# Modulated hybrid block: convolution, pooling and SSD branches, then gated FFN

A Trainium2 kernel in Tile, and a series of changes to it. Each change is traced through the code, then its result is given.

The kernel computes a modulation vector `mod_l`, normalises and modulates the input, and projects it through the units of `win` into convolution, pooling, SSD and gate branches. For most projections TensorE works on operands split into F32R pairs (`hi`, `lo`) with three matmuls per product, while ScalarE and VectorE split weights, evacuate PSUM and run the elementwise work. Results of the branches are spilled to DRAM tiles (`ud`, `zd`, `yd`, `gat`, `mrg`), reloaded, merged and projected by `wso` and `wout`, and a gated FFN with `wgu` and `wdn` follows. Columns 16 and up of `mod_l` are filled one at a time by `ada`, which multiplies a row block of `wada` by `silb[0]` and sums it on VectorE. Tagged slots and tracked dependencies between tiles order the engines and the DMA queues.

## The inputs

The reference program's inputs, by name, type and shape:

~~~text
x: float32 [1, 512, 1024]
c: float32 [1, 1024]
ctx: float32 [1, 256, 1024]
c_ctx: float32 [1024]
w_ada: float32 [1, 1024, 6144]
b_ada: float32 [1, 6144]
norm1_g: float32 [1, 1024]
norm2_g: float32 [1, 1024]
w_in: float32 [1, 1024, 7968]
ssd_conv_w: float32 [1, 5, 1536]
ssd_conv_b: float32 [1, 1536]
ssd_a_log: float32 [1, 2, 16]
ssd_dt_bias: float32 [1, 2, 16]
ssd_d: float32 [1, 16]
ssd_norm_g: float32 [1, 1024]
ssd_w_out: float32 [1, 1024, 1024]
cv_dw_w: float32 [1, 31, 768]
cv_dw_b: float32 [1, 768]
cv_ln_g: float32 [1, 768]
cv_ln_b: float32 [1, 768]
cv_w_out: float32 [1, 768, 1024]
pool_w: float32 [1, 4, 192, 256]
pool_scale: float32 [1, 1024]
w_out: float32 [1, 1024, 1024]
ffn_w_gate: float32 [1, 1024, 2816]
ffn_w_up: float32 [1, 1024, 2816]
ffn_w_down: float32 [1, 2816, 1024]
final_g: float32 [1024]
~~~

## The kernel

This version passes the check below. Parts that the changes do not touch are left out, as marked.

~~~python
from collections import deque
from contextlib import ExitStack, contextmanager
import concourse.bass as bass
import concourse.tile as tile
from concourse import mybir
from concourse._compat import with_exitstack
F32 = mybir.dt.float32
F32R = mybir.dt.float32r
AF = mybir.ActivationFunctionType
ALU = mybir.AluOpType
P = 128
T = 512
TC = 256
KT = 8
EPS = 1e-6
NFF = 22
PLAIN_HEAD = 3
PLAIN_TAIL = 1
NW = 8
NM = 3
GATES_BEFORE_LN = 5
WOUT_HALVED = 3
CONV_STEPS_EARLY = (30, 18)
CONV_STEPS_XBC = (0, 0, 0, 1, 1, 1, 2, 2, 2, 2, 2, 2)
TAILS_KEPT_XBC = (1, 1, 1, 1, 1, 0, 0, 0, 0, 0, 0, 0)
I_CV, I_PL, I_XBC, I_Z, I_G1, I_G0 = 0, 12, 26, 38, 46, 54
VEC_FIELDS = [
# ... lines 28 to 40 left out
VEC_OFF = {}
# ... lines 42 to 45 left out
NVEC = _o
@with_exitstack
def hybrid_block(ctx, tc, x, cx, cck, cc, wad, wada, vec, prm, cst, inv, win, wdt, wcv, wpl, wso, wout, wgu, wdn, out):
    nc = tc.nc
    class Ordered:
        def __init__(self, engine):
            self.engine = engine
        def __getattr__(self, name):
            op = getattr(self.engine, name)
            return lambda *a, **k: tc.keep_in_program_order(op(*a, **k))
    V, S, PE = (Ordered(e) for e in (nc.vector, nc.scalar, nc.tensor))
    per = ctx.enter_context(tc.tile_pool(name="per", bufs=1))
    psum = ctx.enter_context(tc.tile_pool(name="psum", bufs=1, space=bass.MemoryType.PSUM))
    dram = ctx.enter_context(tc.tile_pool(name="dram", bufs=1, space=bass.MemoryType.DRAM))
    uid = [0]
    def nm(s):
        uid[0] += 1
        return f"{s}_{uid[0]}"
    def pt(pool, shape, tag, bufs, dt=F32):
        return pool.tile(shape, dt, tag=tag, name=nm(tag), bufs=bufs)
    def mmp():
        return pt(psum, [P, T], "mm", 3)
    def psp():
        return pt(psum, [P, T], "ps", 4)
    def tmp():
        return pt(per, [P, T], "tmp", 4)
    vec_t = per.tile([P, NVEC], F32, tag="vec", name="vec_t")
    def vc(field, i, n=1):
        o = VEC_OFF[field] + i
        return vec_t[:, o : o + n]
    ident = per.tile([P, P], F32, tag="ident", name="ident")
    inv_t = per.tile([P, 6, 8], F32, tag="inv", name="inv_t")
    prm_t = per.tile([P, 80], F32, tag="prm", name="prm_t")
    junk = per.tile([P, 1], F32, tag="junk", name="junk")
    mean = per.tile([P, P], F32, tag="mean", name="mean")
    V.memset(mean, 1.0 / 1024)
    eps_t = per.tile([P, 1], F32, tag="eps", name="eps_t")
    V.memset(eps_t, EPS)
    mod_l = per.tile([P, 48], F32, tag="modl", name="mod_l")
    mod_c = per.tile([P, 16], F32, tag="modc", name="mod_c")
    m1_l = per.tile([P, 8], F32, tag="m1l", name="m1_l")
    m1_c = per.tile([P, 8], F32, tag="m1c", name="m1_c")
    m2_l = per.tile([P, 8], F32, tag="m2l", name="m2_l")
    neg = per.tile([P, 22], F32, tag="neg", name="neg")
    lng_n, ssg_n, fin_n = neg[:, 0:6], neg[:, 6:14], neg[:, 14:22]
    def load_raw(src, n):
        raw = pt(per, [P, 1024], "wr", 3)
        nc.sync.dma_start(raw[:, :n], src)
        return raw
    def load_unit(src, n=1024, urgent=True):
        raw = load_raw(src, n)
        hi = pt(per, [P, 1024], "whi", 3, F32R)
        lo = pt(per, [P, 1024], "wlo", 3, F32R)
        with tc.high_priority():
            S.copy(hi[:, :n], raw[:, :n])
            if urgent:
                V.tensor_tensor(lo[:, :n], raw[:, :n], hi[:, :n], ALU.subtract)
        if not urgent:
            V.tensor_tensor(lo[:, :n], raw[:, :n], hi[:, :n], ALU.subtract)
        return hi, lo
    def split(dst_hi, dst_lo, src):
        S.copy(dst_hi, src)
        V.tensor_tensor(dst_lo, src, dst_hi, ALU.subtract)
    def mm3(o, w, col, rhs, first, last):
        hi, lo = w
        rh, rl = rhs
        PE.matmul(o, hi[:, col : col + P], rh, start=first, stop=False)
        PE.matmul(o, hi[:, col : col + P], rl, start=False, stop=False)
        PE.matmul(o, lo[:, col : col + P], rh, start=False, stop=last)
    def rnorm(ms, n, r, k=1.0, alloc=tmp):
        y0 = alloc()[:, :n]
        S.activation(y0, ms, AF.Abs_reciprocal_sqrt, bias=eps_t, scale=k)
        a = alloc()[:, :n]
        V.tensor_tensor(a, y0, y0, ALU.mult)
        V.scalar_tensor_tensor(a, ms, EPS / k, a, ALU.add, ALU.mult)
        V.scalar_tensor_tensor(r, a, 3.0 / k, y0, ALU.subtract, ALU.mult)
    def sq_acc(acc, src, first, n, q=None):
        if first:
            S.activation(acc[:, :n], src, AF.Square)
        else:
            q = (tmp() if q is None else q)[:, :n]
            S.activation(q, src, AF.Square)
            V.tensor_tensor(acc[:, :n], acc[:, :n], q, ALU.add)
    ph1 = ExitStack()
    f1 = ph1.enter_context(tc.tile_pool(name="f1", bufs=1))
    def slot_a(dt=F32):
        return pt(f1, [P, 2, T], "A", 3, dt)
    def slot_w(dt=F32, shape=None):
        return pt(f1, shape or [P, T], "W", NW, dt)
    def slot_m(dt=F32, shape=None):
        return pt(f1, shape or [P, T], "M", NM, dt)
    def slot_h(shape, dt=F32):
        return pt(f1, shape, "H", 2, dt)
    def slot_c(dt=F32):
        return pt(f1, [P, 1024], "C5", 4, dt)
    def slot_x(shape):
        return pt(per, shape, "X", 1)
# ... lines 143 to 145 left out
    cck_t = per.tile([P, 48], F32, tag="cck", name="cck_t")
    cct = per.tile([P, KT, 32], F32, tag="cct", name="cct")
# ... lines 148 to 151 left out
    def norm_sum(tiles, n):
        acc = pt(per, [P, T], "sum", 1)
        for t, xt in enumerate(tiles):
            sq_acc(acc, xt, t == 0, n)
        ms = psp()[:, :n]
        PE.matmul(ms, mean, acc[:, :n], start=True, stop=True)
        r = acc[:, :n]
        rnorm(ms, n, r)
        return r
    def make_h(xt, r, m1, s1, hi, lo):
        V.scalar_tensor_tensor(xt, xt, m1, r, ALU.mult, ALU.mult)
        S.activation(xt, xt, AF.Identity, bias=s1)
        split(hi, lo, xt)
    xraw = slot_x([P, 2, KT, 256])
    raws = {}
    def ada_load(i):
        raws[i] = xraw[:, i // 2 % 2] if i % 2 == 0 else slot_h([P, KT, 256])
        nc.sync.dma_start(raws[i], wad[i])
    def first_load(u):
        pre.append((load_raw(win[u], 1024), mmp()))
    keep_warm = pt(psum, [P, 4, P], "y", 1)
    def warm(n):
        for i in range(n):
            PE.matmul(keep_warm[:, i % 4, :], mean, mean, start=True, stop=True)
    def ada_mm(i):
        raw = raws[i]
        o = psp()[:, 0:256]
        for k in range(KT):
            g = slice(32 * (k % 4), 32 * (k % 4) + 32)
            PE.matmul(o[g, :], cct[:, k, :], raw[:, k, :], start=k < 4, stop=k >= 4)
        sb = slot_m()[:, 0:256]
        S.copy(sb, o)
        return sb
    def ada_out(i, sb):
        tp = psp()
        for q in range(2):
            PE.matmul(tp[:, 2 * q : 2 * q + 2], sb[:, q * P : (q + 1) * P], sel[:, 0:2], start=True, stop=True)
        t3 = tp[:, 0:4].rearrange("p (q c) -> p q c", c=2)
        bi = 8 * (1 - i % 2) + i // 2 * 2
        V.tensor_tensor(mod_l[:, bi : bi + 2], t3[:, :, 0], vc("b_ada", bi, 2), ALU.add)
        nc.vector.tensor_tensor(mod_c[:, bi : bi + 2], t3[:, :, 1], vc("b_ada", bi, 2), ALU.add)
        if i % 2 == 0:
            hs = slice(i, i + 2)
            V.scalar_tensor_tensor(m1_l[:, hs], mod_l[:, bi : bi + 2], 1.0, vc("norm1_g", i, 2), ALU.add, ALU.mult)
            V.tensor_scalar(m1_l[:, hs], m1_l[:, hs], -0.5, None, ALU.mult)
    def first(us, ks):
        for u in us:
            for k in ks:
                mm3(pre[u][1], pre[u][0], k * P, hh[k], k == 0, k == KT - 1)
    def first_split(u):
        hi, lo = pt(per, [P, 1024], "whi", 3, F32R), pt(per, [P, 1024], "wlo", 3, F32R)
        split(hi, lo, pre[u][0])
        pre[u] = (hi, lo), pre[u][1]
    def h_scale(*ts):
        for t in ts:
            V.scalar_tensor_tensor(xs[t], xs[t], m1_l[:, t : t + 1], r, ALU.mult, ALU.mult)
    def h_shift(*ts):
        for t in ts:
            s1 = mod_l[:, t : t + 1]
            S.activation(hh[t][0], xs[t], AF.Identity, bias=s1)
        for t in ts:
            s1 = mod_l[:, t : t + 1]
            V.scalar_tensor_tensor(hh[t][1], xs[t], s1, hh[t][0], ALU.add, ALU.subtract)
    def h_full(*ts):
        for t in ts:
            S.activation(xs[t], xs[t], AF.Identity, bias=mod_l[:, t : t + 1])
    def dt_mm(ks, o, h):
        for k in ks:
            g = slice(32 * (k % 4), 32 * (k % 4) + 32)
            hk = h[k] if isinstance(h, list) else h[:, k, :]
            PE.matmul(o[g, :], wdt_t[:, 32 * k : 32 * k + 32], hk, start=k < 4, stop=k >= 4)
# ... lines 223 to 287 left out
    V, S, PE = nc.vector, nc.scalar, nc.tensor
    pre = [o for _, o in pre]
    V.scalar_tensor_tensor(m1_c, mod_c[:, 8:16], 1.0, vc("norm1_g", 0, 8), ALU.add, ALU.mult)
    V.tensor_scalar(m1_c, m1_c, -0.5, None, ALU.mult)
    nc.sync.dma_start(ident, cst[:, 0, :])
    V.tensor_scalar(lng_n, vc("ln_g", 0, 6), -2.0 / 3, None, ALU.mult)
    V.tensor_scalar(ssg_n, vc("ssd_g", 0, 8), -1.0, None, ALU.mult)
    V.tensor_scalar(fin_n, vc("final_g", 0, 8), -0.5, None, ALU.mult)
    nc.sync.dma_start(inv_t, inv)
    nc.sync.dma_start(prm_t, prm)
    def drain(gen):
        for _ in gen:
            pass
    @contextmanager
    def later(n):
        keep = tc.cur_priority
        tc.cur_priority = keep + n
        yield
        tc.cur_priority = keep
    def win_tile(i, bank=mmp):
        if pre:
            return pre.pop(0)
        w = load_unit(win[i])
        o = bank()
        for k in range(KT):
            mm3(o, w, k * P, hh[k], k == 0, k == KT - 1)
        return o
    mrg = dram.tile([P, KT, 2, T], F32, name="mrg")
    gat = dram.tile([P, KT, 2, T], F32, name="gat")
    zd = dram.tile([P, KT, T], F32, name="zd")
    yd = dram.tile([P, KT, T], F32, name="yd")
    ud = dram.tile([P, 6, T], F32, name="ud")
    cumd = dram.tile([2, 4, 16, P], F32, name="cumd")
    def spill_tile(i, dst, silu):
        o = win_tile(i)
        sp = tmp()
        if silu:
            S.activation(sp, o, AF.Silu)
        else:
            S.copy(sp, o)
        nc.sync.dma_start(dst, sp)
    acc_cv = [slot_a() for _ in range(3)]
    def acv(j):
        return acc_cv[j // 2][:, j % 2, :]
    def conv31(j):
        pads, accs = [], []
        for e in range(2):
            i = 2 * j + e
            flat = pt(f1, [P, 711], "U", 2)
            pad = flat.rearrange("p (r w) -> p r w", w=79)
            nc.gpsimd.memset(pad[:, :, 0:15], 0.0)
            nc.sync.dma_start(pad[:, 0:8, 15:79], ud[:, i, :].rearrange("p (r w) -> p r w", w=64))
            def tap(k, flat=flat):
                return flat[:, k : k + 632].rearrange("p (r w) -> p r w", w=79)[:, :, 0:64]
            acc = acv(i).rearrange("p (r w) -> p r w", w=64)
            S.activation(acc, tap(0), AF.Identity, bias=vc("dw_b", i), scale=vc("dw_w", i * 31))
            pads.append(tap)
            accs.append(acc)
        for k in range(1, 31):
            for e in range(2):
                V.scalar_tensor_tensor(
                    accs[e], pads[e](k), vc("dw_w", (2 * j + e) * 31 + k), accs[e], ALU.mult, ALU.add
                )
            yield
    convs = deque()
    def conv_steps(n, ins=None):
        with ExitStack() as st:
            st.enter_context(later(100000))
            if ins is not None:
                st.enter_context(tc.issue_after(ins.ins))
            while n and convs:
                if next(convs[0], 0) == 0:
                    convs.popleft()
                else:
                    n -= 1
    def slot_u():
        return pt(f1, [P, 711], "U", 2)[:, 0:T]
    def cv_norm():
        mu = mmp()
        acc = pt(per, [P, T], "sum", 1)
        V.tensor_tensor(acc, acv(0), acv(1), ALU.add)
        for j in range(2, 6):
            V.tensor_tensor(acc, acc, acv(j), ALU.add)
        PE.matmul(mu, mean, acc, start=True, stop=True)
        for j in range(6):
            V.scalar_tensor_tensor(acv(j), mu, -4.0 / 3, acv(j), ALU.mult, ALU.add)
            sq_acc(acc, acv(j), j == 0, T, slot_u() if j else None)
        var = mu
        PE.matmul(var, mean, acc, start=True, stop=True)
        r = acc
        rnorm(var, T, r, 4.0 / 3, slot_u)
        for j in range(6):
            V.tensor_tensor(acv(j), acv(j), r, ALU.mult)
    def glu_pair(j):
        for i in (2 * j, 2 * j + 1):
            ob = win_tile(I_CV + 2 * i)
            sg = tmp()
            S.activation(sg, ob, AF.Sigmoid)
            oa = win_tile(I_CV + 2 * i + 1)
            V.tensor_tensor(sg, oa, sg, ALU.mult)
            nc.sync.dma_start(ud[:, i, :], sg)
        convs.append(conv31(j))
    xc = slot_x([P, 4, 1024])
    def pool_tile(i, o, res):
        pad = xc[:, 2 + i % 2, :].rearrange("p (r w) -> p r w", w=64)
        nc.gpsimd.memset(pad[:, 0:4, :], 0.0)
        nc.gpsimd.memset(pad[:, 12:16, :], 0.0)
        u = o.rearrange("p (r w) -> p r w", w=64)
        S.copy(pad[:, 4:12, :], u)
        u_sb = slot_m().rearrange("p (r w) -> p r w", w=64)
        S.copy(u_sb, u)
# ... lines 399 to 401 left out
        def shift_add(r0, r1, d):
            V.tensor_tensor(pad[:, r0:r1, :], pad[:, r0:r1, :], pad[:, r0 + d : r1 + d, :], ALU.add)
        def put(sl, src):
            n = sl.stop - sl.start
            V.tensor_tensor(d3[sl], src, inv_t[sl, i, :].unsqueeze(2).to_broadcast([n, 8, 64]), ALU.mult)
        full, low, high = slice(0, P), slice(0, 64), slice(64, P)
        if i == 0:
            shift_add(3, 11, 1)
            put(full, pad[:, 3:11, :])
        elif i == 1:
            shift_add(2, 12, 1)
            put(low, pad[low, 3:11, :])
            shift_add(2, 10, 2)
            put(high, pad[high, 2:10, :])
        elif i == 2:
            shift_add(2, 12, 1)
            shift_add(2, 10, 2)
            put(full, pad[:, 2:10, :])
        elif i == 5:
            shift_add(4, 8, 4)
            shift_add(4, 6, 2)
            shift_add(4, 5, 1)
            put(full, pad[:, 4:5, :].to_broadcast([P, 8, 64]))
        else:
            shift_add(0, 14, 1)
            shift_add(0, 12, 2)
            shift_add(0, 8, 4)
            if i == 3:
                put(full, pad[:, 0:8, :])
            else:
                put(low, pad[low, 0:8, :])
                put(high, pad[high, 4:5, :].to_broadcast([64, 8, 64]))
        V.tensor_tensor(d3, d3, u, ALU.subtract)
        p = slot_c(F32R)
        hi, lo = p[:, 0:T], p[:, T : 2 * T]
        split(hi, lo, dst)
        res.append((hi, lo))
    hc = []
    def ctx_norm():
        x3 = xc[:, 0:2, :].rearrange("p a (t n) -> p (a t) n", n=TC)
        nc.sync.dma_start(x3, cx)
        xs_c = [x3[:, t, :] for t in range(KT)]
        r = norm_sum(xs_c, TC)
        hq = [slot_h([P, 4, 2, TC], F32R) for _ in range(2)]
        for t in range(KT):
            h = hq[t // 4][:, t % 4]
            make_h(xs_c[t], r, m1_c[:, t : t + 1], mod_c[:, t : t + 1], h[:, 0, :], h[:, 1, :])
            hc.append((h[:, 0, :], h[:, 1, :]))
    def pool_all():
        plp, waiting = [], []
        def run_pooled():
            f, m, sg = waiting.pop(0)
            f(m, sg)
        for half in range(2):
            for i in range(3 * half, 3 * half + 3):
                pool_tile(i, win_tile(I_PL + 7 * half + i - 3 * half), plp)
                if waiting:
                    run_pooled()
            praw = load_raw(wpl[half], 1024)
            pw = []
            for e in range(2):
                hi, lo = slot_w(F32R), slot_w(F32R)
                split(hi, lo, praw[:, e * T : (e + 1) * T])
                pw.append((hi, lo))
            def pooled(m, sg, pw=pw):
                oy = psp()
                for q, kt in enumerate(((0, 1), (1, 2), (3, 4), (4, 5))[m // 2]):
                    col = q * 256 + (m % 2) * P
                    mm3(oy, pw[(m // 2) % 2], col, plp[kt], q == 0, q == 1)
                gp = tmp()
                V.scalar_tensor_tensor(gp, oy, vc("pool_s", m), sg, ALU.mult, ALU.mult)
                nc.sync.dma_start(mrg[:, m, 0, :], gp)
            for m in range(4 * half, 4 * half + 4):
                o = win_tile(I_PL + 7 * half + 3 + m - 4 * half)
                sg = tmp()
                S.activation(sg, o, AF.Sigmoid)
                waiting.append((pooled, m, sg))
                if len(waiting) > 1:
                    run_pooled()
        run_pooled()
# ... lines 482 to 485 left out
    dt_mm(range(8), dto, xs)
    dtr = slot_c()[:, 0:T]
    S.copy(dtr, dto)
    ctx_norm()
# ... lines 490 to 493 left out
    dts = f1.tile([P, 6, 32], F32, tag="dts", name="dts")
    dte = f1.tile([P, 14, 32], F32, tag="dte", name="dte")
    wdec = f1.tile([P, 6, 32], F32, tag="wdec", name="wdec")
# ... lines 497 to 505 left out
    sbias = f1.tile([P, 4, 32], F32, tag="sbias", name="sbias")
    msk = f1.tile([P, P], mybir.dt.int32, tag="msk", name="msk")
# ... lines 508 to 576 left out
    bt = f1.tile([P, 2, T], F32, tag="bt", name="bt")
    ct = f1.tile([P, 2, T], F32, tag="ct", name="ct")
    btok = f1.tile([P, 4, 2, P], F32, tag="btok", name="btok")
    btokc = slot_w(shape=[P, 2, 2, P])
    xtok = slot_x([P, 4, 1024])
    pinit = f1.tile([P, 2, 1024], F32, tag="pinit", name="pinit")
    mark = [V.tensor_copy(junk, eps_t)]
    def conv5(i, pad, n):
        a = slot_c()
        S.activation(a[:, 0:n], pad[:, 0:n], AF.Identity, bias=vc("conv_b", i), scale=vc("conv_w", i * 5))
        for k in range(1, 5):
            tap = V.scalar_tensor_tensor(
                a[:, 0:n], pad[:, k : n + k], vc("conv_w", i * 5 + k), a[:, 0:n], ALU.mult, ALU.add
            )
            mark.append(tap)
        return a
    def xbc_tail(i, pad):
        if i >= 10:
            a = conv5(i, pad, T)
            S.activation(ct[:, i - 10, :], a[:, 0:T], AF.Silu)
        elif i >= 8:
            g = i - 8
            a = conv5(i, pad, 772)
            S.activation(bt[:, g, :], a[:, 0:T], AF.Silu)
            S.activation(a[:, 516:772], a[:, 516:772], AF.Silu)
            yield
            tp = psp()
            for z in range(4):
                PE.transpose(tp[:, z * P : (z + 1) * P], bt[:, g, z * P : (z + 1) * P], ident)
            S.copy(btok[:, :, g, :], tp.rearrange("p (z n) -> p z n", n=P))
            tp = psp()
            for z in range(2):
                PE.transpose(tp[:, z * P : (z + 1) * P], a[:, 516 + z * P : 516 + (z + 1) * P], ident)
            S.copy(btokc[:, :, g, :], tp[:, :TC].rearrange("p (z n) -> p z n", n=P))
        else:
            a = conv5(i, pad, 772)
            S.activation(a[:, 0:772], a[:, 0:772], AF.Silu)
            yield
            tp = psp()
            for z in range(4):
                PE.transpose(tp[:, z * P : (z + 1) * P], a[:, z * P : (z + 1) * P], ident)
            S.copy(xtok[:, :, i * P : (i + 1) * P], tp.rearrange("p (z n) -> p z n", n=P))
            tpc = psp()
            for z in range(2):
                PE.transpose(tpc[:, z * P : (z + 1) * P], a[:, 516 + z * P : 516 + (z + 1) * P], ident)
            xw = slot_w(shape=[P, 2, 2, P])
            for d in range(2):
                V.tensor_tensor(
                    xw[:, d, :, :].rearrange("p z (h c) -> p z h c", c=64),
                    tpc[:, :TC].rearrange("p (z h c) -> p z h c", h=2, c=64),
                    wdec[:, 4:6, 16 * d + 2 * i : 16 * d + 2 * i + 2].unsqueeze(3).to_broadcast([P, 2, 2, 64]),
                    ALU.mult,
                )
            st = psp()
            for d in range(2):
                for z in range(2):
                    PE.matmul(
                        st[:, d * P : (d + 1) * P], btokc[:, z, i // 4, :], xw[:, d, z, :], start=z == 0, stop=z == 1
                    )
            S.copy(pinit[:, :, i * P : (i + 1) * P], st[:, :TC].rearrange("p (d n) -> p d n", n=P))
    tails = []
    for q, i in enumerate((8, 9, 10, 11, 0, 1, 2, 3, 4, 5, 6, 7)):
        w = load_unit(win[I_XBC + q])
        o = mmp()
        for k in range(KT):
            mm3(o, w, k * P, hh[k], k == 0, k == KT - 1)
        pad = slot_c()
        nc.gpsimd.memset(pad[:, 0:2], 0.0)
        nc.gpsimd.memset(pad[:, 514:518], 0.0)
        S.copy(pad[:, 2:514], o)
        if i < 10:
            oc = mmp()
            for k in range(KT):
                mm3(oc[:, :TC], w, k * P, hc[k], k == 0, k == KT - 1)
            nc.gpsimd.memset(pad[:, 774:776], 0.0)
            S.copy(pad[:, 518:774], oc[:, :TC])
        conv_steps(CONV_STEPS_XBC[q], mark[-1])
        while len(tails) > TAILS_KEPT_XBC[q]:
            drain(tails.pop(0))
        tails.append(xbc_tail(i, pad))
        next(tails[-1], None)
    for g in tails:
        drain(g)
    msq = f1.tile([P, 2, T], F32, tag="msq", name="msq")
    def ssd_gen(g):
        gs = slice(g * 512, (g + 1) * 512)
        prun = slot_h([P, 4, 512])
        def h3(ap):
            return ap.rearrange("p (h c) -> p h c", c=64)
        def bc(ap):
            return ap.unsqueeze(2).to_broadcast([P, 8, 64])
        def heads(d):
            return slice(16 * d + 8 * g, 16 * d + 8 * g + 8)
        def step(d, z, src, dst):
            xw = slot_w()
            V.tensor_tensor(h3(xw), h3(xtok[:, z, gs]), bc(wdec[:, z, heads(d)]), ALU.mult)
            sp = psp()
            PE.matmul(sp, btok[:, z, g, :], xw, start=True, stop=True)
            V.tensor_tensor(h3(dst), h3(src), bc(dte[:, 10 + z, heads(d)]), ALU.mult)
            V.tensor_tensor(dst, dst, sp, ALU.add)
# ... lines 677 to 682 left out
        for z in range(4):
            zs = slice(z * P, (z + 1) * P)
            zc = slot_w(shape=[P, 4, P])
            nc.sync.dma_start(zc, zd[:, 4 * g : 4 * g + 4, zs])
            dec = []
            for d in range(2):
                dec.append(pt(f1, [P, 8, P], "E", 4))
                nc.sync.dma_start(
                    dec[d].rearrange("p h l -> p (h l)"),
                    cumd[d : d + 1, z, 8 * g : 8 * g + 8, :].rearrange("d h l -> d (h l)").to_broadcast([P, 1024]),
                )
            cb = psp()
# ... lines 695 to 710 left out
            yo = psp()
            PE.matmul(yo, ct[:, g, zs], pb[z], start=True, stop=True)
            V.tensor_tensor(h3(v2), h3(yo), bc(dte[:, z, heads(1)]), ALU.mult)
            V.tensor_tensor(v, v, xd, ALU.add)
# ... lines 715 to 720 left out
            for q in range(4):
                PE.matmul(
                    y[:, q, :], v[:, q * P : (q + 1) * P], ident, start=q == 0, stop=False, is_transpose=True
                )
            for d in range(2):
                for j in range(8):
                    c = 16 * d + 8 * g + j
                    S.activation(dec[d][:, j, :], dec[d][:, j, :], AF.Identity, bias=sbias[:, z, c : c + 1])
            wt = dec[0]
            V.copy_predicated(wt, msk.unsqueeze(1).to_broadcast([P, 8, P]), dec[1])
            wf = wt.rearrange("p h l -> p (h l)")
            S.activation(wf, wf, AF.Exp)
            V.tensor_tensor(wt, wt, cbs.unsqueeze(1).to_broadcast([P, 8, P]), ALU.mult)
            for j in range(8):
                PE.matmul(
                    y[64 * (j % 2) : 64 * (j % 2) + 64, j // 2, :],
                    xtok[:, z, g * 512 + j * 64 : g * 512 + j * 64 + 64],
                    wt[:, j, :],
                    start=False,
                    stop=j > 5,
                )
            V.tensor_tensor(zc, y, zc, ALU.mult)
            sq = slot_w(shape=[P, 4, P])
            S.activation(sq, zc, AF.Square)
            V.tensor_tensor(sq[:, 0:2, :], sq[:, 0:2, :], sq[:, 2:4, :], ALU.add)
            V.tensor_tensor(sq[:, 0, :], sq[:, 0, :], sq[:, 1, :], ALU.add)
            ms = psp()
            PE.matmul(ms[:, :P], mean, sq[:, 0, :], start=True, stop=True)
            S.copy(msq[:, g, zs], ms[:, :P])
            nc.sync.dma_start(yd[:, 4 * g : 4 * g + 4, zs], zc)
            yield
    silb = [None]
    def load_sil(t):
        nc.sync.dma_start(t, cc[0:1, :].to_broadcast([P, 1024]))
        tc.keep_in_program_order(S.activation(t, t, AF.Silu))
        silb[0] = t
    adas = deque()
    for i in range(24):
        adas.append((2 + i // 8, i % 8))
    def ada(n=1):
        for _ in range(n):
            if not adas:
                return
            chunk, t = adas.popleft()
            raw = load_raw(wada[(chunk - 2) * 8 + t], 1024)
            i = chunk * 8 + t
            V.tensor_tensor_reduce(
                raw, raw, silb[0], 1.0, vc("b_ada", i), ALU.mult, ALU.add, mod_l[:, i : i + 1]
            )
    load_sil(slot_c())
    gens = [ssd_gen(0), ssd_gen(1)]
    for g in gens:
        next(g)
    with later(3000):
        for m in range(8):
            spill_tile(I_Z + m, zd[:, m, :], True)
    def gate_tiles(ms):
        for m in ms:
            spill_tile(I_G1 + m, gat[:, m, 1, :], False)
            ada(1)
            spill_tile(I_G0 + m, gat[:, m, 0, :], False)
            ada(1)
    with later(6000):
        gate_tiles(range(GATES_BEFORE_LN))
    conv_steps(1000, mark[-1])
    with later(4000):
        cv_norm()
    with later(7000):
        gate_tiles(range(GATES_BEFORE_LN, 8))
    with later(100000):
        cvy = []
        for j in range(6):
            f = slot_u()
            S.activation(f, acv(j), AF.Silu, bias=vc("ln_b", j), scale=lng_n[:, j : j + 1])
            p = slot_c(F32R) if j < 3 else slot_a(F32R).rearrange("p a b -> p (a b)")
            hi, lo = p[:, 0:T], p[:, T : 2 * T]
            split(hi, lo, f)
            cvy.append((hi, lo))
    with later(9000):
        for m in range(8):
            w = load_unit(wcv[m], 768)
            oc = mmp()
            for k in range(6):
                mm3(oc, w, k * P, cvy[k], k == 0, k == 5)
            sp = tmp()
            S.copy(sp, oc)
            nc.sync.dma_start(mrg[:, m, 1, :], sp)
            ada(1)
    for z in range(4):
        for g in gens:
            next(g)
    tc.cur_priority += 20000
    y_hl = []
    for t in range(KT):
        f = slot_w()
        nc.sync.dma_start(f, yd[:, t, :])
        if t % 4 == 0:
            rnorm(msq[:, t // 4, :], T, msq[:, t // 4, :], 2.0, slot_u)
        V.scalar_tensor_tensor(f, f, ssg_n[:, t : t + 1], msq[:, t // 4, :], ALU.mult, ALU.mult)
        hi, lo = pt(per, [P, T], "hh", 8, F32R), pt(per, [P, T], "hl", 8, F32R)
        split(hi, lo, f)
        y_hl.append((hi, lo))
    mg = []
    for m in range(2):
        a = slot_h([P, 4, T], F32R)
        mg += [(a[:, 0, :], a[:, 1, :]), (a[:, 2, :], a[:, 3, :])]
    for m in range(4):
        mg.append((slot_w(F32R), slot_w(F32R)))
    for m in range(8):
        w = load_unit(wso[m])
        o = mmp()
        for k in range(KT):
            mm3(o, w, k * P, y_hl[k], k == 0, k == KT - 1)
        ga, mo = slot_a(), slot_c().rearrange("p (a b) -> p a b", b=T)
        nc.sync.dma_start(ga, gat[:, m])
        nc.sync.dma_start(mo, mrg[:, m])
        S.activation(ga, ga, AF.Sigmoid)
        V.tensor_tensor(mo[:, 1, :], mo[:, 1, :], ga[:, 1, :], ALU.mult)
        V.tensor_tensor(mo[:, 0, :], mo[:, 0, :], mo[:, 1, :], ALU.add)
        V.tensor_tensor(ga[:, 0, :], o, ga[:, 0, :], ALU.mult)
        V.tensor_tensor(mo[:, 0, :], mo[:, 0, :], ga[:, 0, :], ALU.add)
        mr = mo[:, 0, :]
        split(mg[m][0], mg[m][1], mr)
    x1 = slot_x([P, KT, T])
    acc = pt(per, [P, T], "sum", 1)
    halves = (slice(0, T // 2), slice(T // 2, T))
    whole = (slice(0, T),)
    def project(o, ws, rhs, sl):
        n = sum(kn for _, kn in ws)
        q = 0
        for w, kn in ws:
            for k in range(kn):
                mm3(o[:, sl], w, k * P, tuple(a[:, sl] for a in rhs[q]), q == 0, q == n - 1)
                q += 1
    def residual(m, o, gate, base, sl, q, ms=None):
        V.scalar_tensor_tensor(x1[:, m, sl], o[:, sl], gate, base[:, sl], ALU.mult, ALU.add)
        if ms is None:
            sq_acc(acc[:, sl], x1[:, m, sl], m == 0, sl.stop - sl.start, q)
        else:
            S.activation(q[:, sl], x1[:, m, sl], AF.Square)
            PE.matmul(ms, mean, q[:, sl], start=False, stop=True)
    def rms_head(sl):
        ms = psp()[:, : sl.stop - sl.start]
        PE.matmul(ms, mean, acc[:, sl], start=True, stop=False)
        return ms
    def rms_tail(ms, sl):
        rnorm(ms, sl.stop - sl.start, acc[:, sl])
    def wout_tile(m):
        if m % 2 == 0:
            xp.append(slot_a())
            nc.sync.dma_start(xp[-1], x[:, m : m + 2, :])
        return load_unit(wout[m]), mmp()
    xp, up = [], []
    nh = 8 - WOUT_HALVED
    V.scalar_tensor_tensor(m2_l, mod_l[:, 32:40], 1.0, vc("norm2_g", 0, 8), ALU.add, ALU.mult)
    V.tensor_scalar(m2_l, m2_l, -0.5, None, ALU.mult)
    tc.keep_in_program_order(S.activation(junk, eps_t, AF.Abs_reciprocal_sqrt))
    def prescale(m, sl):
        if m % 2 == 0 and sl.start == 0:
            up.append(slot_c())
        u = up[m // 2][:, (m % 2) * T : (m % 2 + 1) * T]
        S.activation(u[:, sl], x1[:, m, sl], AF.Copy, scale=m2_l[:, m : m + 1])
    pair = [wout_tile(m) for m in range(2)]
    for ks in (range(KT - 1), (KT - 1,)):
        for w, o in pair:
            for k in ks:
# ... lines 887 to 897 left out
    def h2_half(ms, sl):
        rms_tail(ms, sl)
        for t in range(KT):
            u = up[t // 2][:, (t % 2) * T : (t % 2 + 1) * T][:, sl]
            s1 = mod_l[:, 24 + t : 25 + t]
            V.tensor_tensor(u, u, acc[:, sl], ALU.mult)
            S.activation(h2[t][0][:, sl], u, AF.Identity, bias=s1)
            V.scalar_tensor_tensor(h2[t][1][:, sl], u, s1, h2[t][0][:, sl], ALU.add, ALU.subtract)
# ... lines 906 to 915 left out
    f2 = ctx.enter_context(tc.tile_pool(name="f2", bufs=1))
    def ffn_unit(u):
        w = load_unit(wgu[u // 2, :, (u % 2) * 1024 : (u % 2 + 1) * 1024], urgent=u > 2)
        return w, mmp() if u > 2 else psp()
# ... lines 920 to 929 left out
    def plain(u):
        if u < 3:
            return first[u][1]
        w, o = ffn_unit(u)
        project(o, [(w, KT)], h2, whole[0])
        return o
    def gated(up, sg):
        h = pt(f2, [P, T], "hid", NFF)
        V.tensor_tensor(h, up, sg, ALU.mult)
        hid.append(h)
    def plain_pair(i):
        sg = tmp()
        S.activation(sg, plain(2 * i), AF.Silu)
        gated(plain(2 * i + 1), sg)
    H = T // 2
    left, right = slice(0, H), slice(H, T)
    def half_tiles(k0, sl):
        return [tuple(a[:, sl] for a in h2[k0 + k]) for k in range(4)]
    def quad(tag, bufs, dt=F32):
        return pt(f2, [P, 4, H], tag, bufs, dt)
# ... lines 950 to 956 left out
        def put(dst, fn):
            for q in range(2):
                V.tensor_tensor(dst[:, 2 * q : 2 * q + 2, :], *fn(q), ALU.subtract)
            hi, lo = quad("T", 8, F32R), quad("T", 8, F32R)
            split(hi, lo, dst)
            made.append([(hi[:, k, :], lo[:, k, :]) for k in range(4)])
            return dst
# ... lines 964 to 968 left out
    def fast_pair(i):
        g, u = (load_raw(wgu[i, :, e * 1024 : (e + 1) * 1024], 1024) for e in range(2))
        c = slice(0, T), slice(T, 2 * T)
        sa, sb = pt(f2, [P, 2 * T], "S", 2), pt(f2, [P, 2 * T], "S", 2)
        def parts(src, n, tag=None):
            if tag is None:
                hi, lo = pt(per, [P, 1024], "whi", 3, F32R), pt(per, [P, 1024], "wlo", 3, F32R)
            else:
                hi, lo = pt(f2, [P, 1024], "shi", 4, F32R), pt(f2, [P, 1024], "slo", 4, F32R)
            split(hi[:, :n], lo[:, :n], src)
            return hi, lo
# ... lines 980 to 989 left out
        def product(o, w, base, rhs, first):
            for k in range(4):
                cs = slice(base + k * P, base + (k + 1) * P)
                for n, (x, y) in enumerate(((w[0], 0), (w[0], 1), (w[1], 0))):
                    PE.matmul(
                        o[:, left], x[:, cs], rhs[k][y],
                        start=first and k + n == 0, stop=k == 3 and n == 2, skip_group_check=True,
                    )
        def p1():
            product(b1, wa, 0, x11, True)
            with tc.high_priority():
                S.copy(gt[:, left], b1[:, left])
        def p7():
            product(b2, ws, 0, d3, True)
            with tc.high_priority():
                S.copy(ut[:, right], b2[:, left])
        def p6():
            product(b1, ws, T, d2, False)
            with tc.high_priority():
                S.copy(ut[:, left], b1[:, left])
        def p2():
            product(b3, wa, T, x21, True)
            with tc.high_priority():
                V.tensor_tensor(gt[:, left], gt[:, left], b3[:, left], ALU.add)
                S.activation(gt[:, left], gt[:, left], AF.Silu)
        def p5():
            product(b1, wt, 0, d1, False)
            with tc.high_priority():
                V.tensor_tensor(ut[:, right], ut[:, right], b1[:, left], ALU.add)
        def p4():
            product(b2, wu, 0, d4, False)
            with tc.high_priority():
                V.tensor_tensor(ut[:, left], ut[:, left], b2[:, left], ALU.add)
        def p3():
            product(b1, wt, T, x22, False)
            with tc.high_priority():
                S.activation(gt[:, right], b1[:, left], AF.Silu)
                gated(ut, gt)
        return (p1, p7, p6, p2), (p5, p4, p3)
# ... lines 1029 to 1034 left out
    load_sil(f2.tile([P, 1024], F32, tag="sil", name="sil_f"))
    adas.extend((5, q) for q in range(8))
    tail = ()
    for i in range(PLAIN_HEAD, NFF - PLAIN_TAIL):
        head, nxt = fast_pair(i)
        for n in range(4):
            head[n]()
            if n < len(tail):
                tail[n]()
        tail = nxt
# ... lines 1045 to 1047 left out
        plain_pair(i)
    hs = []
    for q in range(NFF // 2):
        tags = ("shi", "slo") if q < 4 else ("T", "T") if q < 8 else ("S", "S") if q < 9 else None
        if tags:
            pair = [pt(f2, [P, 2, T], tag, {"T": 8, "S": 2}.get(tag, 4), F32R) for tag in tags]
        for e in range(2):
            if tags:
                hi, lo = (a[:, e, :] for a in pair)
            else:
                hi, lo = (pt(per, [P, T], "hh", 8, F32R) for _ in range(2))
            split(hi, lo, hid[2 * q + e])
            hs.append((hi, lo))
    hid = hs
    acc = pt(per, [P, T], "sum", 1)
    for m in range(8):
        ada(1)
        o = mmp()
        ws = [(load_unit(wdn[m, :, k0 * P : (k0 + kn) * P], kn * P), kn) for k0, kn in ((0, 8), (8, 8), (16, 6))]
        for sl in halves if m == 7 else whole:
            ms = rms_head(sl) if m == 7 else None
            project(o, ws, hid, sl)
            residual(m, o, mod_l[:, 40 + m : 41 + m], x1[:, m, :], sl, pt(per, [P, T], "hl", 8), ms)
            S.activation(x1[:, m, sl], x1[:, m, sl], AF.Copy, scale=fin_n[:, m : m + 1])
            if m < 7:
                continue
            rms_tail(ms, sl)
            n = T // 2
            for q in range(4):
                ot = pt(f2, [P, 2, n], "hid", NFF)
                V.tensor_tensor(
                    ot, x1[:, 2 * q : 2 * q + 2, sl], acc[:, sl].unsqueeze(1).to_broadcast([P, 2, n]), ALU.mult
                )
                nc.sync.dma_start(out[:, 2 * q : 2 * q + 2, sl], ot)
def _layout(inputs):
    import numpy as np
    f = {k: np.asarray(v) for k, v in inputs.items()}
    def ch(v):
        v = np.asarray(v).reshape(-1, P)
        return v.T
    def act(a):
        return np.ascontiguousarray(a.T.reshape(-1, P, a.shape[0]).transpose(1, 0, 2))
    def tiles(w):
        k, n = w.shape
        t = w.reshape(k // P, P, n // P, P).transpose(2, 1, 0, 3)
        return np.ascontiguousarray(t.reshape(n // P, P, k))
# ... lines 1094 to 1096 left out
    cck = np.stack([f["c"][0], f["c_ctx"]], axis=1).reshape(KT, P, 2).transpose(1, 0, 2).reshape(P, 16)
    sel = (np.arange(P)[:, None] % 32 == np.arange(32)[None, :]).astype(np.float32)
    d["cck"] = np.ascontiguousarray(np.concatenate([cck, sel], axis=1))
    wa = f["w_ada"][0][:, :2048].reshape(KT, P, 2, 4, 256).transpose(3, 2, 1, 0, 4)[:, ::-1]
    d["wad"] = np.ascontiguousarray(wa).reshape(8, P, KT, 256)
    d["cc"] = np.ascontiguousarray(np.stack([f["c"][0], f["c_ctx"]]))
    d["wada"] = np.ascontiguousarray(f["w_ada"][0][:, 2048:].T.reshape(32, P, 1024))
    k = np.arange(P)
    cw = f["ssd_conv_w"][0].reshape(5, 12, P).transpose(2, 1, 0).reshape(P, 60)
# ... lines 1106 to 1160 left out
_ORDER = [
    "x", "cx", "cck", "cc", "wad", "wada", "vec", "prm", "cst", "inv", "win", "wdt", "wcv", "wpl", "wso", "wout", "wgu", "wdn",
]
def kernel(**inputs):
# ... lines 1165 to 1170 left out
    for name in _ORDER:
        a = np.ascontiguousarray(d[name])
        arrays[f"in_{name}_dram"] = a
        args.append(
            nc.dram_tensor(f"in_{name}_dram", a.shape, mybir.dt.from_np(a.dtype), kind="ExternalInput").ap()
        )
    args.append(nc.dram_tensor("out_0_dram", (P, KT, T), F32, kind="ExternalOutput").ap())
# ... lines 1178 to 1183 left out
~~~

## The check

Each version is built for the chip and then run in the instruction-level simulator with its race detector on. The run must end, and the outputs must be finite and agree with the reference within bounds. A version can fail by a data race (a PSUM bank conflict among them), a semaphore race, a deadlock, NaN or inf, wrong values, a read of memory that it has not written, or a refusal by the build. The simulator fills memory that was never written with NaN and refuses most reads of bytes that still belong to an earlier tile. Tile gives a tile its slot at its first write; tiles of one tag take their slots in the order in which the code first writes them, while other ready work may be reordered; a deadlock over slots is found when the kernel is built.

## Change 1, to the kernel above

~~~diff
--- before.py
+++ after.py
@@ -756,7 +756,7 @@
         silb[0] = t
     adas = deque()
     for i in range(24):
-        adas.append((2 + i // 8, i % 8))
+        adas.append(((2, 4, 3)[i // 8], i % 8))
     def ada(n=1):
         for _ in range(n):
             if not adas:
~~~

The change reorders the 24 entries of `adas`, so that chunk 4 of the modulation vector is computed before chunk 3. Two things are to be checked: whether every entry is popped by `ada` before `m2_l`, `residual` and `h2_half` read its column of `mod_l`, and whether each entry still pairs the matching row of `wada`, column of `b_ada` and column of `mod_l`.

`gate_tiles` calls `ada(1)` twice per m, over `range(GATES_BEFORE_LN)` with five values and then over `range(GATES_BEFORE_LN, 8)` with three: 16 pops. The `wcv` loop adds eight, which makes 24. Each call issues its `tensor_tensor_reduce` at once. All 24 stand ahead of `x1 = slot_x([P, KT, T])`, and `m2_l`, `residual` and `h2_half` come after that line. Columns 16 to 39 therefore have their writers before any of those reads, whichever chunk goes first. Chunk 5 is appended later to an empty deque, and pass m of the last loop pops (5, m) before `residual` reads column 40 + m.

The index `i = chunk * 8 + t` selects both `vc("b_ada", i)` and `mod_l[:, i : i + 1]`. The row is `(chunk - 2) * 8 + t`, which equals i - 16. `_layout` builds `wada` from the columns of `w_ada` from 2048 on, 128 to a row, so row i - 16 begins at column 2048 + 128(i - 16) = 128i. Chunk and t travel as one tuple, so reordering tuples leaves every pairing intact.

Verdict: it passes the check.

Result: the version passed the check.

## Change 2, to the kernel above

This one passes the check and is taken as given; a later change starts from it.

~~~diff
--- before.py
+++ after.py
@@ -361,7 +361,7 @@
                 else:
                     n -= 1
     def slot_u():
-        return pt(f1, [P, 711], "U", 2)[:, 0:T]
+        return pt(f1, [P, T], "U", 2)
     def cv_norm():
         mu = mmp()
         acc = pt(per, [P, T], "sum", 1)
~~~

## Change 3, on top of change 2

~~~diff
--- before.py
+++ after.py
@@ -89,7 +89,7 @@
     neg = per.tile([P, 22], F32, tag="neg", name="neg")
     lng_n, ssg_n, fin_n = neg[:, 0:6], neg[:, 6:14], neg[:, 14:22]
     def load_raw(src, n):
-        raw = pt(per, [P, 1024], "wr", 3)
+        raw = pt(per, [P, 1024], "wr", 4)
         nc.sync.dma_start(raw[:, :n], src)
         return raw
     def load_unit(src, n=1024, urgent=True):
@@ -330,23 +330,19 @@
     def acv(j):
         return acc_cv[j // 2][:, j % 2, :]
     def conv31(j):
-        pads, accs = [], []
+        ins, accs = [], []
         for e in range(2):
             i = 2 * j + e
-            flat = pt(f1, [P, 711], "U", 2)
-            pad = flat.rearrange("p (r w) -> p r w", w=79)
-            nc.gpsimd.memset(pad[:, :, 0:15], 0.0)
-            nc.sync.dma_start(pad[:, 0:8, 15:79], ud[:, i, :].rearrange("p (r w) -> p r w", w=64))
-            def tap(k, flat=flat):
-                return flat[:, k : k + 632].rearrange("p (r w) -> p r w", w=79)[:, :, 0:64]
-            acc = acv(i).rearrange("p (r w) -> p r w", w=64)
-            S.activation(acc, tap(0), AF.Identity, bias=vc("dw_b", i), scale=vc("dw_w", i * 31))
-            pads.append(tap)
-            accs.append(acc)
-        for k in range(1, 31):
+            u = slot_u()
+            nc.sync.dma_start(u, ud[:, i, :])
+            S.activation(acv(i), u, AF.Identity, bias=vc("dw_b", i), scale=vc("dw_w", i * 31 + 15))
+            ins.append(u.rearrange("p (r w) -> p r w", w=64))
+            accs.append(acv(i).rearrange("p (r w) -> p r w", w=64))
+        for d in (s * n for n in range(1, 16) for s in (1, -1)):
+            o, q = slice(max(0, -d), 64 - max(0, d)), slice(max(0, d), 64 - max(0, -d))
             for e in range(2):
                 V.scalar_tensor_tensor(
-                    accs[e], pads[e](k), vc("dw_w", (2 * j + e) * 31 + k), accs[e], ALU.mult, ALU.add
+                    accs[e][:, :, o], ins[e][:, :, q], vc("dw_w", (2 * j + e) * 31 + 15 + d), accs[e][:, :, o], ALU.mult, ALU.add
                 )
             yield
     convs = deque()
@@ -446,7 +442,7 @@
         for t in range(KT):
             h = hq[t // 4][:, t % 4]
             make_h(xs_c[t], r, m1_c[:, t : t + 1], mod_c[:, t : t + 1], h[:, 0, :], h[:, 1, :])
-            hc.append((h[:, 0, :], h[:, 1, :]))
+            hc.append((h[:, 0, :], h.rearrange("p a n -> p (a n)")))
     def pool_all():
         plp, waiting = [], []
         def run_pooled():
@@ -634,6 +630,28 @@
                         st[:, d * P : (d + 1) * P], btokc[:, z, i // 4, :], xw[:, d, z, :], start=z == 0, stop=z == 1
                     )
             S.copy(pinit[:, :, i * P : (i + 1) * P], st[:, :TC].rearrange("p (d n) -> p d n", n=P))
+    silb = [None]
+    def load_sil(t):
+        nc.sync.dma_start(t, cc[0:1, :].to_broadcast([P, 1024]))
+        tc.keep_in_program_order(S.activation(t, t, AF.Silu))
+        silb[0] = t
+    adas = deque()
+    for i in range(24):
+        adas.append(((2, 4, 3)[i // 8], i % 8))
+    loaded = deque()
+    def ada_rest(n=99):
+        while loaded and n:
+            i, raw = loaded.popleft()
+            V.tensor_tensor_reduce(raw, raw, silb[0], 1.0, vc("b_ada", i), ALU.mult, ALU.add, mod_l[:, i : i + 1])
+            n -= 1
+    def ada(n=1):
+        for _ in range(n):
+            if adas:
+                chunk, t = adas.popleft()
+                loaded.append((chunk * 8 + t, load_raw(wada[(chunk - 2) * 8 + t], 1024)))
+            if len(loaded) > 1 or not adas:
+                ada_rest(1)
+    load_sil(f1.tile([P, 1024], F32, tag="sil1", name="sil1"))
     tails = []
     for q, i in enumerate((8, 9, 10, 11, 0, 1, 2, 3, 4, 5, 6, 7)):
         w = load_unit(win[I_XBC + q])
@@ -647,10 +665,14 @@
         if i < 10:
             oc = mmp()
             for k in range(KT):
-                mm3(oc[:, :TC], w, k * P, hc[k], k == 0, k == KT - 1)
+                ks = slice(k * P, k * P + P)
+                PE.matmul(oc, w[0][:, ks], hc[k][1], start=k == 0, stop=False, skip_group_check=True)
+                PE.matmul(oc[:, :TC], w[1][:, ks], hc[k][0], start=False, stop=k == KT - 1, skip_group_check=True)
             nc.gpsimd.memset(pad[:, 774:776], 0.0)
             S.copy(pad[:, 518:774], oc[:, :TC])
+            V.tensor_tensor(pad[:, 518:774], oc[:, TC:], pad[:, 518:774], ALU.add)
         conv_steps(CONV_STEPS_XBC[q], mark[-1])
+        ada(q > 1)
         while len(tails) > TAILS_KEPT_XBC[q]:
             drain(tails.pop(0))
         tails.append(xbc_tail(i, pad))
@@ -749,25 +771,6 @@
             S.copy(msq[:, g, zs], ms[:, :P])
             nc.sync.dma_start(yd[:, 4 * g : 4 * g + 4, zs], zc)
             yield
-    silb = [None]
-    def load_sil(t):
-        nc.sync.dma_start(t, cc[0:1, :].to_broadcast([P, 1024]))
-        tc.keep_in_program_order(S.activation(t, t, AF.Silu))
-        silb[0] = t
-    adas = deque()
-    for i in range(24):
-        adas.append((2 + i // 8, i % 8))
-    def ada(n=1):
-        for _ in range(n):
-            if not adas:
-                return
-            chunk, t = adas.popleft()
-            raw = load_raw(wada[(chunk - 2) * 8 + t], 1024)
-            i = chunk * 8 + t
-            V.tensor_tensor_reduce(
-                raw, raw, silb[0], 1.0, vc("b_ada", i), ALU.mult, ALU.add, mod_l[:, i : i + 1]
-            )
-    load_sil(slot_c())
     gens = [ssd_gen(0), ssd_gen(1)]
     for g in gens:
         next(g)
@@ -777,9 +780,8 @@
     def gate_tiles(ms):
         for m in ms:
             spill_tile(I_G1 + m, gat[:, m, 1, :], False)
-            ada(1)
             spill_tile(I_G0 + m, gat[:, m, 0, :], False)
-            ada(1)
+            ada(m % 4 == 3)
     with later(6000):
         gate_tiles(range(GATES_BEFORE_LN))
     conv_steps(1000, mark[-1])
@@ -805,7 +807,7 @@
             sp = tmp()
             S.copy(sp, oc)
             nc.sync.dma_start(mrg[:, m, 1, :], sp)
-            ada(1)
+            ada(m % 2)
     for z in range(4):
         for g in gens:
             next(g)
@@ -841,6 +843,9 @@
         V.tensor_tensor(mo[:, 0, :], mo[:, 0, :], ga[:, 0, :], ALU.add)
         mr = mo[:, 0, :]
         split(mg[m][0], mg[m][1], mr)
+        ada(1)
+        if m == 7:
+            ada_rest()
     x1 = slot_x([P, KT, T])
     acc = pt(per, [P, T], "sum", 1)
     halves = (slice(0, T // 2), slice(T // 2, T))
@@ -1060,6 +1065,7 @@
             hs.append((hi, lo))
     hid = hs
     acc = pt(per, [P, T], "sum", 1)
+    ada(1)
     for m in range(8):
         ada(1)
         o = mmp()
~~~

The change drops padding from `conv31`, widens a context matmul into `oc`, starts `ada` earlier with reductions deferred through `loaded`, and gives `"wr"` four slots. Two things are to be checked: whether each half of `oc` accumulates exactly its own products before both are added, and whether every raw in `loaded` frees its `"wr"` slot and fills its `mod_l` column before that column is read.

`oc` is 512 F32 columns, one bank. `hc[k][1]` now lays hi and lo side by side, so the matmul with `w[0]` puts hi·hi in the left half and hi·lo in the right; the one with `w[1]` adds lo·hi to `oc[:, :TC]`. Only the first of sixteen matmuls has start set, and it covers all 512 columns. The Trainium skill, page "PSUM — Partial Sum Buffer", says that such a matmul clears the bank's written bits and overwrites, and that later ones add where the bit is set. `S.copy` and the `V.tensor_tensor` add then sum both halves in `pad`. In `conv31`, an activation first writes every column of `acv(i)` from tap 15, and tap 15 + d is then added at the columns w of a row for which w + d lies in 0 to 63; the products left out are those with the old padding zeros.

`ada` pops ten entries for `q > 1`, two in `gate_tiles` (m = 3, 7), four in the `wcv` loop and eight in the `wso` loop: 24. From the second call on, each reduces the older of two raws and frees its slot, so `loaded` needs two of four. `ada_rest()` at m == 7 reduces the last, ahead of `m2_l`. For chunk 5, the added `ada(1)` loads (5, 0); pass m reduces column 40 + m before `residual` reads it, pass 7 through `not adas`.

Verdict: it passes the check.

Result: the version passed the check.

## Change 4, on top of change 3

~~~diff
--- before.py
+++ after.py
@@ -89,7 +89,7 @@
     neg = per.tile([P, 22], F32, tag="neg", name="neg")
     lng_n, ssg_n, fin_n = neg[:, 0:6], neg[:, 6:14], neg[:, 14:22]
     def load_raw(src, n):
-        raw = pt(per, [P, 1024], "wr", 4)
+        raw = pt(per, [P, 1024], "wr", 3)
         nc.sync.dma_start(raw[:, :n], src)
         return raw
     def load_unit(src, n=1024, urgent=True):
@@ -638,19 +638,19 @@
     adas = deque()
     for i in range(24):
         adas.append(((2, 4, 3)[i // 8], i % 8))
-    loaded = deque()
-    def ada_rest(n=99):
-        while loaded and n:
-            i, raw = loaded.popleft()
+    loaded = []
+    def ada_rest():
+        while loaded:
+            i, raw = loaded.pop()
             V.tensor_tensor_reduce(raw, raw, silb[0], 1.0, vc("b_ada", i), ALU.mult, ALU.add, mod_l[:, i : i + 1])
-            n -= 1
     def ada(n=1):
         for _ in range(n):
+            ada_rest()
             if adas:
                 chunk, t = adas.popleft()
-                loaded.append((chunk * 8 + t, load_raw(wada[(chunk - 2) * 8 + t], 1024)))
-            if len(loaded) > 1 or not adas:
-                ada_rest(1)
+                raw = pt(per, [P, 1024], "ar", 1)
+                nc.gpsimd.dma_start(raw, wada[(chunk - 2) * 8 + t])
+                loaded.append((chunk * 8 + t, raw))
     load_sil(f1.tile([P, 1024], F32, tag="sil1", name="sil1"))
     tails = []
     for q, i in enumerate((8, 9, 10, 11, 0, 1, 2, 3, 4, 5, 6, 7)):
@@ -672,7 +672,7 @@
             S.copy(pad[:, 518:774], oc[:, :TC])
             V.tensor_tensor(pad[:, 518:774], oc[:, TC:], pad[:, 518:774], ALU.add)
         conv_steps(CONV_STEPS_XBC[q], mark[-1])
-        ada(q > 1)
+        ada(q > 2)
         while len(tails) > TAILS_KEPT_XBC[q]:
             drain(tails.pop(0))
         tails.append(xbc_tail(i, pad))
@@ -771,6 +771,25 @@
             S.copy(msq[:, g, zs], ms[:, :P])
             nc.sync.dma_start(yd[:, 4 * g : 4 * g + 4, zs], zc)
             yield
+    silb = [None]
+    def load_sil(t):
+        nc.sync.dma_start(t, cc[0:1, :].to_broadcast([P, 1024]))
+        tc.keep_in_program_order(S.activation(t, t, AF.Silu))
+        silb[0] = t
+    adas = deque()
+    for i in range(24):
+        adas.append(((2, 4, 3)[i // 8], i % 8))
+    def ada(n=1):
+        for _ in range(n):
+            if not adas:
+                return
+            chunk, t = adas.popleft()
+            raw = load_raw(wada[(chunk - 2) * 8 + t], 1024)
+            i = chunk * 8 + t
+            V.tensor_tensor_reduce(
+                raw, raw, silb[0], 1.0, vc("b_ada", i), ALU.mult, ALU.add, mod_l[:, i : i + 1]
+            )
+    load_sil(f1.tile([P, 1024], F32, tag="sil1", name="sil1"))
     gens = [ssd_gen(0), ssd_gen(1)]
     for g in gens:
         next(g)
@@ -781,7 +800,7 @@
         for m in ms:
             spill_tile(I_G1 + m, gat[:, m, 1, :], False)
             spill_tile(I_G0 + m, gat[:, m, 0, :], False)
-            ada(m % 4 == 3)
+            ada(m % 2)
     with later(6000):
         gate_tiles(range(GATES_BEFORE_LN))
     conv_steps(1000, mark[-1])
@@ -834,8 +853,8 @@
         for k in range(KT):
             mm3(o, w, k * P, y_hl[k], k == 0, k == KT - 1)
         ga, mo = slot_a(), slot_c().rearrange("p (a b) -> p a b", b=T)
-        nc.sync.dma_start(ga, gat[:, m])
-        nc.sync.dma_start(mo, mrg[:, m])
+        nc.gpsimd.dma_start(ga, gat[:, m])
+        nc.gpsimd.dma_start(mo, mrg[:, m])
         S.activation(ga, ga, AF.Sigmoid)
         V.tensor_tensor(mo[:, 1, :], mo[:, 1, :], ga[:, 1, :], ALU.mult)
         V.tensor_tensor(mo[:, 0, :], mo[:, 0, :], mo[:, 1, :], ALU.add)
@@ -843,7 +862,7 @@
         V.tensor_tensor(mo[:, 0, :], mo[:, 0, :], ga[:, 0, :], ALU.add)
         mr = mo[:, 0, :]
         split(mg[m][0], mg[m][1], mr)
-        ada(1)
+        ada(m < 7)
         if m == 7:
             ada_rest()
     x1 = slot_x([P, KT, T])
~~~

The change loads `ada` rows into a one-slot tag `"ar"`, moves some loads to the gpsimd queue, and defines `silb`, `load_sil`, `adas` and `ada` again after `ssd_gen`. Two things are to be checked: whether the first `"sil1"` tile is released before the second is written, and whether the calls of `ada` fill every `mod_l` column before `m2_l` and `h2_half` read it.

`"sil1"` has one buffer in `f1`. The old `ada` runs for q = 3 to 11: nine loads and eight reduces, columns 16 to 23, all reading the first tile. The ninth raw, for column 32, stays in `loaded`. `silb = [None]` rebinds the variable that `ada_rest` looks up, so that raw will use the second tile. Every reader of the first tile is traced before the second `load_sil`, whose write waits for the release. This place holds.

The second `adas` begins again with 24 pairs. The new `ada` pops at m = 1, 3, 5, 7 in `gate_tiles`, at the same four m in the `wcv` loop, and at m = 0 to 6 in the `wso` loop: 15. They write columns 16 to 23 again and 32 to 38; `ada_rest()` rewrites 32. `ada_out` writes only columns 0 to 15.

Column 39 thus has no writer when `m2_l` is computed from `mod_l[:, 32:40]`; pair (4, 7) is popped by the `ada(1)` just ahead of the last loop. Columns 24 to 31 are missing too, but `h2_half` reads them for a `u` that `prescale` made with `m2_l`, so column 39 is met first.

Verdict: it reads memory that it has not written, or goes out of bounds.

Result: the version read memory that it had not written, or went out of bounds.

~~~text
RuntimeError: Attempt to read data for sbuf tensor mod_l_72 (id: 13) accessed memory that's partially uninitialized
~~~

## Change 5, on top of change 3

~~~diff
--- before.py
+++ after.py
@@ -89,7 +89,7 @@
     neg = per.tile([P, 22], F32, tag="neg", name="neg")
     lng_n, ssg_n, fin_n = neg[:, 0:6], neg[:, 6:14], neg[:, 14:22]
     def load_raw(src, n):
-        raw = pt(per, [P, 1024], "wr", 4)
+        raw = pt(per, [P, 1024], "wr", 3)
         nc.sync.dma_start(raw[:, :n], src)
         return raw
     def load_unit(src, n=1024, urgent=True):
~~~

The change reduces the slots of tag `"wr"` in `load_raw` from four to three. Two things are to be checked: whether raws waiting in `loaded`, together with those that `load_unit` and `fast_pair` allocate, can proceed in order through three slots, and whether the `tensor_tensor_reduce` that releases a waiting raw depends on no instruction that itself needs a later `"wr"` slot.

Between two calls of `ada`, `loaded` holds at most one raw. Each `load_unit` traces its `S.copy` to `hi` and its subtraction to `lo` right behind its load, and these are the only readers of its raw, so it gives up its slot ahead of the next load. When `ada` loads again, two raws are in `loaded` until `ada_rest(1)` takes the older. Taken in code order, at most two slots are held and the third is spare. `ada_rest()` at m == 7 empties `loaded` before the FFN, so `g` and `u` of `fast_pair` take two of three.

The reduce reads the raw, `silb[0]` and a column of `vec_t`, and writes the raw and one column of `mod_l`. The raw's DMA precedes it, and the tile in `silb[0]` was loaded from `cc` by `load_sil` before the first of those raws. The raw of the next call is loaded ahead of the reduce in the code, but the reduce takes nothing from it. A waiting raw can therefore always be reduced and released without a later `"wr"` slot, and no circle of slots closes.

Verdict: it passes the check.

Result: the version passed the check.

## Change 6, on top of change 3

~~~diff
--- before.py
+++ after.py
@@ -89,7 +89,7 @@
     neg = per.tile([P, 22], F32, tag="neg", name="neg")
     lng_n, ssg_n, fin_n = neg[:, 0:6], neg[:, 6:14], neg[:, 14:22]
     def load_raw(src, n):
-        raw = pt(per, [P, 1024], "wr", 4)
+        raw = pt(per, [P, 1024], "wr", 3)
         nc.sync.dma_start(raw[:, :n], src)
         return raw
     def load_unit(src, n=1024, urgent=True):
@@ -638,19 +638,19 @@
     adas = deque()
     for i in range(24):
         adas.append(((2, 4, 3)[i // 8], i % 8))
-    loaded = deque()
-    def ada_rest(n=99):
-        while loaded and n:
-            i, raw = loaded.popleft()
+    loaded = []
+    def ada_rest():
+        while loaded:
+            i, raw = loaded.pop()
             V.tensor_tensor_reduce(raw, raw, silb[0], 1.0, vc("b_ada", i), ALU.mult, ALU.add, mod_l[:, i : i + 1])
-            n -= 1
     def ada(n=1):
         for _ in range(n):
+            ada_rest()
             if adas:
                 chunk, t = adas.popleft()
-                loaded.append((chunk * 8 + t, load_raw(wada[(chunk - 2) * 8 + t], 1024)))
-            if len(loaded) > 1 or not adas:
-                ada_rest(1)
+                raw = pt(per, [P, 1024], "ar", 1)
+                nc.gpsimd.dma_start(raw, wada[(chunk - 2) * 8 + t])
+                loaded.append((chunk * 8 + t, raw))
     load_sil(f1.tile([P, 1024], F32, tag="sil1", name="sil1"))
     tails = []
     for q, i in enumerate((8, 9, 10, 11, 0, 1, 2, 3, 4, 5, 6, 7)):
@@ -672,7 +672,7 @@
             S.copy(pad[:, 518:774], oc[:, :TC])
             V.tensor_tensor(pad[:, 518:774], oc[:, TC:], pad[:, 518:774], ALU.add)
         conv_steps(CONV_STEPS_XBC[q], mark[-1])
-        ada(q > 1)
+        ada(q > 2)
         while len(tails) > TAILS_KEPT_XBC[q]:
             drain(tails.pop(0))
         tails.append(xbc_tail(i, pad))
@@ -781,7 +781,7 @@
         for m in ms:
             spill_tile(I_G1 + m, gat[:, m, 1, :], False)
             spill_tile(I_G0 + m, gat[:, m, 0, :], False)
-            ada(m % 4 == 3)
+            ada(m % 2)
     with later(6000):
         gate_tiles(range(GATES_BEFORE_LN))
     conv_steps(1000, mark[-1])
@@ -843,7 +843,7 @@
         V.tensor_tensor(mo[:, 0, :], mo[:, 0, :], ga[:, 0, :], ALU.add)
         mr = mo[:, 0, :]
         split(mg[m][0], mg[m][1], mr)
-        ada(1)
+        ada(m < 7)
         if m == 7:
             ada_rest()
     x1 = slot_x([P, KT, T])
~~~

The change returns `"wr"` to three slots, loads `ada` rows by gpsimd DMA into a one-slot tag `"ar"`, and shifts some calls of `ada`. Two things are to be checked: whether each raw in `"ar"` is reduced before the next is written there, and whether the calls of `ada` and `ada_rest` complete all 24 entries before `m2_l` reads `mod_l`.

The first statement of the loop in `ada` is `ada_rest()`, which empties `loaded` and traces the `tensor_tensor_reduce` of the waiting raw. Only then does `nc.gpsimd.dma_start` write a new tile of `"ar"`. The reduce needs its raw, `silb[0]` and a column of `vec_t`, nothing from the next load. On the single slot the order is load, reduce, release, load, and `loaded` never holds more than one raw. The DMA into the reused slot waits for the release, though another engine issues it.

`ada(q > 2)` pops for q = 3 to 11, nine entries. `ada(m % 2)` pops four in `gate_tiles` and four in the `wcv` loop, and `ada(m < 7)` pops seven: 24. The calls themselves reduce 23 of them. At m == 7 the call runs zero times and `ada_rest()` reduces the last, so columns 16 to 39 are written ahead of `m2_l`.

For chunk 5, the `ada(1)` ahead of the last loop loads (5, 0). Pass m first reduces column 40 + m and then loads the next, so `residual` finds its gate; pass 7 reduces column 47.

Verdict: it passes the check.

Result: the version passed the check.

## Change 7, on top of change 3

~~~diff
--- before.py
+++ after.py
@@ -89,7 +89,7 @@
     neg = per.tile([P, 22], F32, tag="neg", name="neg")
     lng_n, ssg_n, fin_n = neg[:, 0:6], neg[:, 6:14], neg[:, 14:22]
     def load_raw(src, n):
-        raw = pt(per, [P, 1024], "wr", 4)
+        raw = pt(per, [P, 1024], "wr", 3)
         nc.sync.dma_start(raw[:, :n], src)
         return raw
     def load_unit(src, n=1024, urgent=True):
@@ -672,7 +672,7 @@
             S.copy(pad[:, 518:774], oc[:, :TC])
             V.tensor_tensor(pad[:, 518:774], oc[:, TC:], pad[:, 518:774], ALU.add)
         conv_steps(CONV_STEPS_XBC[q], mark[-1])
-        ada(q > 1)
+        ada(q > 2)
         while len(tails) > TAILS_KEPT_XBC[q]:
             drain(tails.pop(0))
         tails.append(xbc_tail(i, pad))
@@ -781,7 +781,7 @@
         for m in ms:
             spill_tile(I_G1 + m, gat[:, m, 1, :], False)
             spill_tile(I_G0 + m, gat[:, m, 0, :], False)
-            ada(m % 4 == 3)
+            ada(m % 2)
     with later(6000):
         gate_tiles(range(GATES_BEFORE_LN))
     conv_steps(1000, mark[-1])
@@ -834,8 +834,8 @@
         for k in range(KT):
             mm3(o, w, k * P, y_hl[k], k == 0, k == KT - 1)
         ga, mo = slot_a(), slot_c().rearrange("p (a b) -> p a b", b=T)
-        nc.sync.dma_start(ga, gat[:, m])
-        nc.sync.dma_start(mo, mrg[:, m])
+        nc.gpsimd.dma_start(ga, gat[:, m])
+        nc.gpsimd.dma_start(mo, mrg[:, m])
         S.activation(ga, ga, AF.Sigmoid)
         V.tensor_tensor(mo[:, 1, :], mo[:, 1, :], ga[:, 1, :], ALU.mult)
         V.tensor_tensor(mo[:, 0, :], mo[:, 0, :], mo[:, 1, :], ALU.add)
@@ -843,7 +843,7 @@
         V.tensor_tensor(mo[:, 0, :], mo[:, 0, :], ga[:, 0, :], ALU.add)
         mr = mo[:, 0, :]
         split(mg[m][0], mg[m][1], mr)
-        ada(1)
+        ada(m < 7)
         if m == 7:
             ada_rest()
     x1 = slot_x([P, KT, T])
~~~

The change returns `"wr"` to three slots, shifts some calls of `ada`, and issues the loads of `ga` and `mo` from the gpsimd queue. Two things are to be checked: whether the loads of `ga` and `mo` wait for the writes to `gat` and `mrg`, and whether all 24 entries of `adas` pass through three `"wr"` slots and are reduced before `m2_l` reads `mod_l`.

`gat` and `mrg` come from the `dram` pool, so accesses to them are tracked. `spill_tile` stores both halves of `gat[:, m]`; `pooled` stores `mrg[:, m, 0, :]` and the `wcv` loop `mrg[:, m, 1, :]`. All are traced ahead of the `wso` loop, and each load overlaps two stores and waits for both. The Trainium skill, page "DMA: Bandwidth & Descriptors", states that a shared queue does not order two DMAs and that the full completion count does. Loads on the gpsimd queue keep that wait.

`ada` pops nine entries for q = 3 to 11, four in `gate_tiles`, four in the `wcv` loop and seven for `m < 7`: 24. From the second call on, each reduces the older of two raws, and `ada_rest()` at m == 7 takes the last before `m2_l`. A `load_unit` raw is read only by its own copy and subtraction, traced directly behind its load. In code order at most two of three `"wr"` slots are held. A reduce needs only its raw, `silb[0]` and `vec_t`, so a waiting raw never depends on a later slot.

Verdict: it passes the check.

Result: the version passed the check.
